# A change to a kernel

A Trainium2 kernel in raw Bass. Each change is traced through the code before it is run; then its result is given, and at the end why.

## The inputs

From the reference program:

~~~python
D_MODEL = 1024
BATCH = 1
SEQ = 512
DEPTH = 1
DEC_BATCH = 8
DEC_SEQ = 8
PAST_LEN = 1024
PAGE_SIZE = 128
N_HEADS = 16
N_KV_HEADS = 4
HEAD_DIM = D_MODEL // N_HEADS
GROUP = N_HEADS // N_KV_HEADS
WINDOW = 128
ATTN_BLOCK = WINDOW
D_ATTN = N_HEADS * HEAD_DIM
D_KV = N_KV_HEADS * HEAD_DIM
REC_HEADS = 8
REC_DK = 128
REC_DV = D_MODEL // REC_HEADS
D_REC_K = REC_HEADS * REC_DK
D_REC_V = REC_HEADS * REC_DV
REC_CHUNK = 64
D_FF = 4 * D_MODEL
N_MOD = 6
EPS = 1e-6
MASK_VALUE = -1e30
IN_SIZES = (D_ATTN, D_KV, D_KV, D_REC_K, D_REC_K, D_REC_V, D_REC_V, D_MODEL, D_MODEL)
IN_COLS = sum(IN_SIZES)
kernel_name = 'hybrid_swa_sink_alibi_hgrn2_adaln_step'
_drawn_inputs = setup_inputs
def setup_inputs(seed: int = 0) -> dict:
    key = jax.random.key(seed)
    ks = jax.random.split(key, 22)
    w_buf = min(WINDOW, PAST_LEN)
    def nrm(k, shape, scale):
        return jax.random.normal(k, shape, jnp.float32) * scale
    return {
        'x_prompt': nrm(ks[0], (BATCH, SEQ, D_MODEL), 1.0),
        'x_sample': nrm(ks[1], (DEC_BATCH, DEC_SEQ, D_MODEL), 1.0),
        'cache_win_k': nrm(ks[2], (DEPTH, DEC_BATCH, w_buf, N_KV_HEADS, HEAD_DIM), 1.0),
        'cache_win_v': nrm(ks[3], (DEPTH, DEC_BATCH, w_buf, N_KV_HEADS, HEAD_DIM), 1.0),
        'state_hgrn': nrm(ks[4], (DEPTH, DEC_BATCH, REC_HEADS, REC_DK, REC_DV), 0.3),
        'c_prompt': nrm(ks[5], (BATCH, D_MODEL), 1.0),
        'c_sample': nrm(ks[6], (DEC_BATCH, D_MODEL), 1.0),
        'norm_mix': 1.0 + nrm(ks[7], (DEPTH, D_MODEL), 0.02),
        'norm_mlp': 1.0 + nrm(ks[8], (DEPTH, D_MODEL), 0.02),
        'w_ada': nrm(ks[9], (DEPTH, D_MODEL, N_MOD * D_MODEL), 0.5 * D_MODEL ** -0.5),
        'b_ada': nrm(ks[10], (DEPTH, N_MOD * D_MODEL), 0.02),
        'w_in': nrm(ks[11], (DEPTH, D_MODEL, IN_COLS), D_MODEL ** -0.5),
        'attn_sinks': nrm(ks[12], (DEPTH, N_HEADS), 0.5),
        'hgrn_lb_logits': nrm(ks[13], (DEPTH, D_REC_K), 0.5),
        'hgrn_norm': 1.0 + nrm(ks[14], (DEPTH, D_REC_V), 0.02),
        'w_out': nrm(ks[15], (DEPTH, D_MODEL, D_MODEL), D_MODEL ** -0.5),
        'w_up': nrm(ks[16], (DEPTH, D_MODEL, D_FF), D_MODEL ** -0.5),
        'w_down': nrm(ks[17], (DEPTH, D_FF, D_MODEL), D_FF ** -0.5),
        'final_norm': 1.0 + nrm(ks[18], (D_MODEL,), 0.02),
    }
def setup_inputs(seed=0):
    import zlib
    import numpy as np
    out = dict(_drawn_inputs(seed))
    spreads = {}
    factors = {'state_hgrn': 8.0,
     'norm_mix': 2.82,
     'norm_mlp': 6.358,
     'attn_sinks': 29.853,
     'hgrn_norm': 8.0,
     'final_norm': 8.563}
    for name, (base, spread) in spreads.items():
        noise = np.random.default_rng([zlib.crc32(name.encode()), seed]).standard_normal(out[name].shape)
        drawn = base * np.exp(spread * noise) if base else spread * noise
        out[name] = __import__('jax').numpy.asarray(drawn.astype(out[name].dtype))
    for name, factor in factors.items():
        out[name] = (out[name] * factor).astype(out[name].dtype)
    return out
~~~

## The kernel

This version passes the check below. Parts that the changes do not touch are left out, as marked.

~~~python
import concourse.bass as bass
from concourse import mybir
from contextlib import ExitStack
F32 = mybir.dt.float32
F32R = mybir.dt.float32r
U8 = mybir.dt.uint8
ALU = mybir.AluOpType
ACT = mybir.ActivationFunctionType
AX = mybir.AxisListType
P = 128
DM = 1024
KT = DM // P
# ... lines 13 to 15 left out
TOK = SEQ + SMP
HALF = TOK // 2
# ... lines 18 to 24 left out
UC = 256
# ... lines 26 to 30 left out
MASK = (NL - 1) * HALF + TOK
# ... lines 32 to 40 left out
def units():
# ... lines 42 to 57 left out
    out += [("up", 0), ("up", 1)]
    for g in range(1, 8):
        out += [("up", 2 * g), ("up", 2 * g + 1), ("dn", 2 * g - 2), ("dn", 2 * g - 1)]
    return out + [("dn", 14), ("dn", 15)]
UNITS = units()
NTILES = dict(ada=1, v=5, ri=5, dn=4)
READER = dict(ada="dve", k="act", v="act", q="act", rf="act", ri="act", ga="act", gr="act", up="act",
              rq="tanh", rg="tanh", out="dve", dn="dve")
CHUNKS = dict(ada=1, v=2, ri=2, dn=2)
SUMMED = 4
CG = 32
FRONT = 8
ADA = [u for u, x in enumerate(UNITS) if x[0] == "ada"]
LATE = [u for u, x in enumerate(UNITS) if x[0] == "ada" and x[1] >= 20]
MID = [u for u in ADA if u >= FRONT and u not in LATE]
RING = [u for u in range(FRONT, len(UNITS)) if u not in ADA]
SLOT = {u: n % 2 for n, u in enumerate(RING)}
# ... lines 75 to 81 stand in the diff
WX = ["S3", "S2", "S4"]
TX = ["T2", "T1", "T3", "T4"]
class Tile:
    def __init__(self, t, u, kind, i, n, split, pair):
        self.t, self.u, self.kind, self.i, self.n, self.split, self.pair = t, u, kind, i, n, split, pair
        self.half = None
def halved(tiles_):
    out = tiles_[:-4]
    for x, h in [(x, h) for h in range(2) for x in tiles_[-4:]]:
        y = Tile(len(out), x.u, x.kind, x.i, x.n, x.split, (out[-1].pair + 1) % 2)
        y.half = h
        out.append(y)
    return out
def parts(x):
    if x.u in SEVEN:
        return 0 if x.n else len(PRODUCTS)
    return 1 if x.half is not None else CHUNKS.get(x.kind, 4)
def tiles():
    order, u = [], 0
    while u < len(UNITS):
        mine = [(u, n) for n in range(NTILES.get(UNITS[u][0], 2))]
# ... lines 103 to 107 left out
    out, splits, turn = [], [u for u, (kind, _) in enumerate(UNITS) if kind != "ada"], 0
    for u, n in order:
        kind, i = UNITS[u]
        split = None if kind == "ada" else splits.index(u)
        if u in MID:
            out.append(Tile(len(out), u, kind, i, n, split, (turn + 1) % 2))
        elif u < FRONT:
            out.append(Tile(len(out), u, kind, i, n, split, 4 + u % 4))
        elif kind == "v" and n < 2:
            out.append(Tile(len(out), u, kind, i, n, split, 2 + n))
        elif u in LATE:
            out.append(Tile(len(out), u, kind, i, n, split, 6 + i % 2))
        elif u in SEVEN:
            out.append(Tile(len(out), u, kind, i, n, split, 8 + n))
        else:
            out.append(Tile(len(out), u, kind, i, n, split, turn % 2))
            turn += 1
    return halved(out)
TILES = tiles()
SPLITS = [u for u, (kind, _) in enumerate(UNITS) if kind != "ada"]
CUTS = [len(PIECES) if u in SEVEN else 4 for u in SPLITS]
LAST = {u: max(x.t for x in TILES if x.u == u) for u in range(len(UNITS))}
FINAL = [x for x in TILES if x.kind == "dn" and x.i >= 14]
FINAL_K = [4 * (x.i - 14) + x.n for x in FINAL]
FINAL_COLS = {None: slice(0, TOK), 0: slice(0, 2 * P), 1: slice(2 * P, TOK)}
COPIES = [sum(2 - (x.half == 0) for x in FINAL[:j]) for j in range(len(FINAL) + 1)]
# ... lines 134 to 146 stand in the diff
AW = 2 * P + 2
def prep_slots():
    for s in range(PREP):
        yield [("a_score", s), ("a_max", s)]
def attention_slots():
    for s in range(PREP, STEPS + 3):
        ev = []
        if PREP + 1 <= s < STEPS + 1:
            ev += [("a_scale", s - 1)]
        if s < STEPS:
            ev += [("a_score", s), ("a_max", s)]
# ... lines 158 to 179 left out
def walk():
    first = {}
    for x in TILES:
        first.setdefault((x.kind, x.i), x.t)
    def spread(slots, begin, end):
        slots, chunks = list(slots), [(x.t, c) for x in TILES[begin:end] if x.u not in MID for c in range(parts(x))]
        for n, ev in enumerate(slots):
# ... lines 187 to 192 left out
        return x.kind in ("q", "rq") and first["q", 1] <= x.t < first["ga", 0]
    yield ("front",)
    k_tile = TILES[first["k", 0]]
    late = [x for x in TILES if x.u in LATE]
# ... lines 197 to 202 left out
    pairs = [TILES[p:p + 2] for p in range(0, FRONT, 2)]
# ... lines 204 to 211 left out
    yield ("load", AFTER[SPLITS[0]])
# ... lines 213 to 233 left out
    for x in TILES[FRONT:]:
# ... lines 235 to 242 left out
        if x.kind == "up" and x.i == 0 and x.n == 0:
            yield ("hi", x.split + 1)
            yield ("lo", x.split + 1, 0)
            yield ("finish_stats", 1)
            yield from product(late[0])
            yield from product(late[1])
            yield ("modulate", 1, 0)
            yield from sums(late[0])
            yield ("modulate", 1, 2)
            yield from sums(late[1])
        for c in range(parts(x)):
            if x is not k_tile or c == 3:
                yield ("mm", x, c)
            at_ = x.n * parts(x) + c
            if squared is not None and at_ == 0:
                yield ("low", squared, 0)
            elif squared is not None and at_ == 2:
# ... lines 260 to 264 left out
            if guest and c == 2:
                yield ("ada_sum", guest)
                yield ("evac", guest)
                if guest.u != MID[-1]:
                    yield ("load_mid", MID[MID.index(guest.u) + 1])
            if x.kind == "up" and x.i == 0 and x.n == 0 and c < 3:
                if c:
                    yield from sums(late[c + 1])
                if c < 2:
                    yield from product(late[c + 2])
                    yield ("modulate", 1, 2 * c + 4)
# ... lines 276 to 285 stand in the diff
                yield ("relu", squared)
            elif squared is not None and at_ == 1:
                yield ("squared", squared)
            if merging and c in (0, 2):
                yield ("merge", merging, c // 2)
                merging = None if c else merging
            at = x.n * parts(x) + c if x.half != 1 else 4
            if (x.kind, x.i) != ("up", 0) and x.split + 1 < len(SPLITS) and at < CUTS[x.split + 1]:
                if at == 0:
                    yield ("hi", x.split + 1)
                yield ("lo", x.split + 1, at)
                if at == CUTS[x.split + 1] - 1 and SPLITS[x.split + 1] in AFTER:
                    yield ("load", AFTER[SPLITS[x.split + 1]])
# ... lines 299 to 307 left out
        if x.u in SEVEN:
# ... lines 309 to 327 left out
        if x.kind == "rg":
            merging = x
            if x.t == LAST[x.u] and x.i == 3:
# ... lines 331 to 339 left out
        if x in FINAL:
            turning = FINAL.index(x)
# ... lines 342 to 348 left out
def program(nc, a, o):
# ... lines 350 to 352 left out
    with ctx:
# ... lines 354 to 365 left out
        part = [sb(f"part{i}", [P, UC]) for i in range(2)]
# ... lines 367 to 376 left out
        rb = sb("rb", [P, TOK])
        tmp = [sb(f"tmp{i}", [P, TOK]) for i in range(4)]
# ... lines 379 to 383 left out
        def stage(*tensors):
            st, out = ExitStack(), []
            for name, shape, *dt in tensors:
                out.append(sb(name, shape, *(dt or [F32]), st))
            st.close()
            return out
        ZS = [2 * TOK, 2 * TOK, 2 * TOK, 5 * UC]
        (xn, cn, cgate, vrow, *ada) = stage(
            ("xn", [P, TT + 1, DM]), ("cn", [NSEQ, DM]), ("cgate", [NSEQ, DM]), ("vrow", [NVEC, P]),
            *[(f"ada{i}", [P, UW]) for i in range(FRONT)])
        (xhat0,) = stage(("xhat0", [P, KT, TOK]))
        (Kc, levels_f, _, KcT, Qblk, _, Vc, biasP, dist, pr0, pr1, probsT, qT, kT, V, biasS, mid) = stage(
            ("Kc", [P, NB, KV * HD]), ("levels_f", [P, MASK]),
            ("gap0", [P, sum(ZS) - NB * KV * HD - MASK]),
            ("KcT", [P, NB, 2, P]), ("Qblk", [P, 2, NB, P]), ("gap1", [P, sum(ZS) - 4 * NB * P]),
            ("Vc", [P, NB, KV * HD]), ("biasP", [P, 2, AW]), ("dist", [P, 2, 2 * P]),
            ("pr0", [P, 2, AW]), ("pr1", [P, 2, AW]), ("probsT", [P, 512]),
            ("qT", [P, KT, TOK]), ("kT", [P, 4, TOK]), ("V", [P, TT + 1, KV * HD]), ("biasS", [P, P + 2 + 120]),
            ("mid", [P, UW]))
        probs = [pr0[:], pr1[:], rb[:, 0:2 * AW].rearrange("p (e c) -> p e c", e=2)]
        g_names = []
        for s in range(2):
            g_names += [(f"l{s}", [P, 2, TOK]), (f"kr{s}", [P, 2, TOK]), (f"qs{s}", [P, 2, TOK]), (f"rv{s}", [P, TT + 1, UC])]
        (l0, kr0, qs0, rv0, l1, kr1, qs1, rv1, orec, D, eD, qe0, qe1, ke0, ke1, att0, att1, osc, g0, g1, khT, S, S0, S1, vblk, qs_) = stage(
            *g_names, ("orec", [P, KT, TOK]), ("D", [P, TOK + QUADS]), ("eD", [P, TOK + QUADS]),
            ("qe0", [P, TOK + CG // 2]), ("qe1", [P, TOK + CG // 2]), ("ke0", [P, TOK + SMP]), ("ke1", [P, TOK + SMP]),
            ("att0", [P, TOK]), ("att1", [P, TOK]), ("osc", [P, TOK]), ("g0", [P, DECAY[P] + TT]), ("g1", [P, DECAY[P] + TT]),
            ("khT", [P, TT + 1, P]), ("S", [P, TT, P]), ("S0", [P, NB, P]), ("S1", [P, NB, P]), ("vblk", [SMP, NB // 2, P]), ("qs_", [P, 2, P]))
# ... lines 412 to 425 stand in the diff
        PS = ctx.enter_context(nc.psum_tensor("PS", [P, 8, 512], F32))
        A = [PS[:, 4 + i, :] for i in range(4)]
        s_const = sem("s_const")
        s_x = sem("s_x")
        s_cache, s_tables = sem("s_cache"), sem("s_tables")
        s_raw = [sem(f"s_raw{i}") for i in range(2)]
        s_spill = sem("s_spill")
        s_back = sem("s_back")
        s_s0 = sem("s_s0")
        s_state_out = sem("s_state_out")
        s_win = sem("s_win")
# ... lines 437 to 465 left out
        s_sq2, s_ahi, s_alo = sem("s_sq2"), sem("s_ahi"), sem("s_alo")
        s_tx, s_thi, s_tlo = sem("s_tx"), sem("s_thi"), sem("s_tlo")
        s_sum, s_prod, s_kept, s_freed, s_added, s_rhi, s_rlo = (sem(n) for n in ("s_sum", "s_prod", "s_kept", "s_freed", "s_added", "s_rhi", "s_rlo"))
# ... lines 469 to 474 left out
            def done(ins, s=None, by=1):
                s = own if s is None else s
                seen[s] = seen.get(s, 0) + by
                ins.then_inc(s, by)
                eng.wait_ge(s, seen[s])
            return done
        def pair_of(x):
            return PS[:, 2 * x.pair:2 * x.pair + 2, 0:HALF]
        def square(k):
            return tmp[k % 4] if k else rb
# ... lines 485 to 496 left out
        def weights(x, part, k, c0, cols=P):
            w = wR[split_index(x.split)]
            width = 512 if x.kind == "dn" else UC
            return w[:, part, k * width + c0:k * width + c0 + cols]
        def blocks(t, m, w):
            return t[:, 0:w].rearrange("p (a m) -> p a m", m=m)
        def decay(r, m, w):
            return G[r % 2][:, DECAY[m]:DECAY[m] + w // m].rearrange("p (a two) -> p a two", two=2)
        def cut(t, b):
            k, m = 4 * (int(b[1]) - 1), P * (int(b[0]) - 1)
            return t.rearrange("p (k c) -> p k c", c=UC)[:, k:k + 4, m:m + P]
        def columns(t):
            return t[:, 0:4 * P].rearrange("p (k c) -> p k c", c=P)
        def summed(b):
            return tmp[2 if b == "S3" else 3]
        def piece(n, b):
# ... lines 513 to 531 stand in the diff
            n = 2 * x.i + x.n
            return (n // 4 % 2) * 4 + n % 4
        def raw_loads(u):
            return sum(16 for v in RING if v <= u and SLOT[v] == SLOT[u])
        def sample(s):
            hp, b = ORDER[s - PREP]
            return b if hp is None else None
        def prompt_step(s):
            hp, n = ORDER[s - PREP]
            return hp, n, hp // 2, (0, 1) if n else (1,)
        block = ctx.enter_context(nc.Block())
        @block.sync
        def _(sp):
# ... lines 545 to 547 left out
            def load(u):
                kind, i = UNITS[u]
                if u in BEFORE:
                    sp.wait_ge(s_lo, cuts(SPLITS.index(BEFORE[u]) + 1))
                s = s_raw[SLOT[u]]
                dst = raw[SLOT[u]][:].rearrange("p (k c) -> p k c", c=UC)
                if kind == "dn":
                    g, half = divmod(i, 2)
                    src = a["w_down"][0][g * 512:(g + 1) * 512, half * 512:(half + 1) * 512]
                    dst = raw[SLOT[u]][:].rearrange("p (k c) -> p k c", c=512)
                elif kind == "out":
                    src = a["w_out"][0][:, i * UC:(i + 1) * UC]
                elif kind == "up":
# ... lines 561 to 564 left out
                sp.dma_start(dst, src.rearrange("(k p) c -> p k c", p=P)).then_inc(s, 16)
            def front_loads():
# ... lines 567 to 569 left out
                for u in range(FRONT):
                    at = UNITS[u][1] * UC
# ... lines 572 to 576 left out
            def load_mid(u):
                n = MID.index(u)
                sp.wait_ge(s_mm, LAST[MID[n - 1]] + 1 if n else FRONT)
                at = UNITS[u][1] * UC
# ... lines 581 to 596 left out
            for ev, *x in walk():
# ... lines 598 to 617 left out
                elif ev == "g_start":
                    r = x[0]
                    if r == 0:
                        sp.wait_ge(s_win, (2 + 2 * NB) * 16)
                        sp.wait_ge(s_otc, STEPS - PREP)
                        sp.wait_ge(s_mm, LAST[MID[-1]] + 1)
# ... lines 624 to 634 left out
                elif ev == "evac" and x[0].kind == "rg" and x[0].t == LAST[x[0].u] and x[0].i == 3:
# ... lines 636 to 640 left out
                    for i, u in enumerate(LATE):
                        at = UNITS[u][1] * UC
                        sp.dma_start(late[i][:].rearrange("p (k c) -> p k c", c=UC),
# ... lines 644 to 656 left out
        def _(pe):
# ... lines 658 to 678 left out
            def stats(n, half=None):
                if n == 2:
                    pe.wait_ge(s_acc, 2 * SUMMED + ADDED.index((half, SUMMED)) + 1)
# ... lines 682 to 684 left out
                    for k, src in [(0, rb)] + [(k, square(k)) for k in range(SUMMED + 1, KT)]:
                        if k:
                            j = max(j for j, x in enumerate(FINAL) if (x.half, FINAL_K[j]) == (half, k))
# ... lines 688 to 695 left out
                for k, src in [(0, rb)] + [(k, square(k)) for k in range(SUMMED + 1, KT)]:
                    if k:
                        pe.wait_ge(s_sq, n * KT + k + 1)
                    for h in range(2):
                        mm = pe.matmul(PS[:, stats_bank(n) + h, 0:HALF], ones[:], src[:, h * HALF:(h + 1) * HALF], start=(k == 0), stop=(k == KT - 1))
                mm.then_inc(s_stat, 1)
            def product(x, c):
                j = SEVEN.index(x.u)
                wa, tb, i, start = PRODUCTS[c]
                bank = bank_of(x, i)
                pe.wait_ge(s_lo, cuts(x.split, PIECES.index(wa) + 1))
                if j == 0 and c == 0:
                    pe.wait_ge(s_dve_free, count_read(LAST[LATE[-1]], "dve"))
# ... lines 709 to 716 stand in the diff
                elif c == 3:
                    if j:
                        pe.wait_ge(s_added, 3 * j)
                else:
# ... lines 721 to 727 stand in the diff
                    if tb in TX:
                        t = [tR[:, TX.index(tb), part, k * HALF:(k + 1) * HALF] for part in range(2)]
                    else:
                        kk, h = 4 * (int(tb[0]) - 1), int(tb[1]) - 1
                        t = [hR[:, part, (kk + k) * TOK + h * HALF:(kk + k) * TOK + (h + 1) * HALF] for part in range(2)]
                    for n, (l, r) in enumerate(((0, 0), (0, 1), (1, 0))):
                        mm = pe.matmul(bank[:, 0:HALF], w[l], t[r], start=(start and k == 0 and n == 0), stop=(k == 3 and n == 2), skip_group_check=True)
                if c == len(PRODUCTS) - 1:
                    mm.then_inc(s_mm, 2)
                else:
                    mm.then_inc(s_prod, 1)
            def tile_part(x, c):
                if x.u in SEVEN:
# ... lines 741 to 743 left out
                if c == 0:
                    y = FREED[x.t]
                    if y is not None:
                        reader = READER[y.kind]
                        pe.wait_ge(dict(act=s_act_free, dve=s_dve_free, tanh=s_tused)[reader], count_read(y.t, reader))
                    if x.kind == "ada" and x.u < FRONT:
                        pe.wait_ge(s_ada[x.u], 16)
                    elif x.u in LATE:
                        pe.wait_ge(s_late[LATE.index(x.u)], 16)
                    elif x.kind == "ada":
                        pe.wait_ge(s_mid, 16 * (MID.index(x.u) + 1))
                    elif x.n == 0:
                        pe.wait_ge(s_lo, cuts(x.split + 1))
                if x.kind == "ada":
                    w = ada[x.u] if x.u < FRONT else late[LATE.index(x.u)] if x.u in LATE else mid
# ... lines 759 to 763 left out
                if x.kind in ("v", "ri"):
                    for k in range(4 * c, 4 * c + 4):
                        lhs = [hR[:, part, k * TOK + x.n * P:k * TOK + (x.n + 1) * P] for part in range(2)]
                        for n, (l, w) in enumerate(((0, 0), (0, 1), (1, 0))):
# ... lines 768 to 772 left out
                if (x.kind, x.i) in JOINT:
# ... lines 774 to 776 left out
                    if c == 0 and y is not None:
                        pe.wait_ge(dict(act=s_act_free, dve=s_dve_free, tanh=s_tused)[READER[y.kind]], count_read(y.t, READER[y.kind]))
                    for k in (2 * c, 2 * c + 1):
                        pe.wait_ge(s_hlo, (KT if x.kind == "up" else 0) + k + 1)
                        for m in range(2):
                            for h in range(2):
                                for n, (w, r) in enumerate(((0, 0), (0, 1), (1, 0))):
                                    rhs = hR[:, r, k * TOK + h * HALF:k * TOK + (h + 1) * HALF]
                                    mm = pe.matmul(PS[:, 2 * ((x.pair + m) % 2) + h, 0:HALF], weights(x, w, k, m * P), rhs,
                                                   start=(k == 0 and n == 0), stop=(k == KT - 1 and n == 2))
                    if c == 3:
                        mm.then_inc(s_mm, 2)
                    return
                if x.half is not None:
                    h, ks, col = x.half, range(4), x.n * P
                elif x.kind == "dn":
                    h, ks, col = c, range(4), x.n * P
                else:
                    h, ks, col = c // 2, range(4 * (c % 2), 4 * (c % 2) + 4), x.n * P
                last = KT - 1 if x.kind != "dn" else 3
                for k in ks:
# ... lines 798 to 807 stand in the diff
                        if x.i == 0 and x.n == 0 and h == 0:
                            pe.wait_ge(s_mix, 2 * k + 2)
                        rhs = [actR[:, k, part, h * HALF:(h + 1) * HALF] for part in range(2)]
                    else:
                        rhs = [hR[:, part, k * TOK + h * HALF:k * TOK + (h + 1) * HALF] for part in range(2)]
                    for n, (w, r) in enumerate(((0, 0), (0, 1), (1, 0))):
                        size = HALF if x.half is None else FINAL_COLS[h].stop - FINAL_COLS[h].start
                        mm = pe.matmul(PS[:, 2 * x.pair + h, 0:size], weights(x, w, k, col), rhs[r],
                                       start=(k == 0 and n == 0), stop=(k == last and n == 2))
                if c == parts(x) - 1:
                    mm.then_inc(s_mm, 1)
            def ada_sum(x):
                n = ADA.index(x.u)
                pe.wait_ge(s_part, n + 1)
                for m in range(2):
                    mm = pe.matmul(ada_banks(x)[1][:, m * NSEQ:(m + 1) * NSEQ], part[n % 2][:, m * P:(m + 1) * P], collect[:], start=True, stop=True)
                mm.then_inc(s_asum, 1)
            def a_score(s):
                if s >= 1:
                    pe.wait_ge(s_max, s)
                if s < PREP:
                    if s == 0:
                        pe.wait_ge(s_cache, 2 * 16)
                        pe.wait_ge(s_dve_free, FRONT)
                        pe.wait_ge(s_act_free, count_read(LAST[UNITS.index(("v", 0))], "act"))
# ... lines 833 to 848 left out
                if hp % 2 == 0 and n == 0:
                    pe.wait_ge(s_act_free, count_read(LAST[UNITS.index(("q", hp // 2))], "act"))
# ... lines 851 to 897 left out
            def g_level(r, l):
# ... lines 899 to 916 left out
                if m < NT:
                    mm = pe.matmul(blocks(bank[:, SEQ // 2:HALF], m, SMP // 2), k[:, SEQ:TOK + SMP],
# ... lines 919 to 965 left out
            def g_norm(r):
                pe.wait_ge(s_osq, r + 1)
                for h in range(2):
                    mm = pe.matmul(A[2 + h][:, 0:HALF], ones[:], ATT[r % 2][:, h * HALF:(h + 1) * HALF], start=True, stop=True)
                mm.then_inc(s_ost, 1)
            def y_turn(j):
# ... lines 972 to 975 left out
                for n, i in enumerate(range(TT) if half is None else (2 * half, 2 * half + 1)):
# ... lines 977 to 1014 left out
        def _(act):
# ... lines 1016 to 1018 left out
                if not seen["logs"]:
                    act.preload_act_table_set("natural_log_exp_and_others")
                seen["logs"] = True
            def hi(n, q):
                u = SPLITS[n]
                if q == 0:
                    act.wait_ge(s_raw[SLOT[u]], raw_loads(u))
                    if n >= 2:
                        act.wait_ge(s_mm, LAST[SPLITS[n - 2]] + 1)
                if u in SEVEN:
                    b = PIECES[q]
# ... lines 1030 to 1036 stand in the diff
                cols = slice(q * UW // 4, (q + 1) * UW // 4)
                done(act.activation(wR[split_index(n)][:, 0, cols], raw[SLOT[u]][:, cols], ACT.Copy), s_hi)
            def halve(c):
                act.wait_ge(s_tx, c + 1)
                done(act.activation(tR[:, c, 0, :], tF[:, c, 1, :], ACT.Copy), s_thi)
            def seven(x, c):
                j = SEVEN.index(x.u)
                if c == 1:
                    return
                if c == 5:
                    act.wait_ge(s_added, 3 * j + 3)
                    done(act.activation(kept(x, 0)[:], kept(x, 0)[:], ACT.Relu))
                    squares_of(x, 0)
                    return
                if c == 6:
# ... lines 1052 to 1063 stand in the diff
                j = SEVEN.index(x.u)
                act.wait_ge(s_mm, x.t + 1)
                act.wait_ge(s_added, 3 * j + 2)
                done(act.activation(halves_of(x, 1)[0], bank_of(x, 0)[:, 0:HALF], ACT.Relu), s_freed)
                done(act.activation(halves_of(x, 1)[1], halves_of(x, 1)[1], ACT.Relu))
            def squares_of(x, n):
                i = 2 * x.i + n
                if i >= 8:
                    act.wait_ge(s_mm, LAST[UNITS.index(("dn", 2 * (i // 4 - 2) + 1))] + 1)
                t = kept(x, n)[:]
                done(act.activation(t, t, ACT.Square))
                done(act.activation(actR[:, i // 4 % 2 * 4 + i % 4, 0, :], t, ACT.Copy), s_rhi)
# ... lines 1076 to 1091 left out
            def last_squares(j):
# ... lines 1093 to 1096 left out
                if k > SUMMED:
                    act.wait_ge(s_acc, 2 * SUMMED + ADDED.index((None, k - 4)) + 1)
                if x.half != 0:
                    act.wait_ge(s_x2, KT + sum(y.half != 0 for y in FINAL[:j + 1]))
# ... lines 1101 to 1104 left out
            def rms(bank, size, signal):
                for h in range(2):
                    done(act.activation(rb[:, h * HALF:(h + 1) * HALF], PS[:, bank + h, 0:HALF], ACT.Ln, scale=1.0 / size, bias=eps[:, 0:1]))
                done(act.activation(rb[:], rb[:], ACT.Exp, scale=-0.5), signal)
# ... lines 1109 to 1124 left out
            def modulate(n, k0):
                sh, sc = (0, KT) if n == 0 else (3 * KT, 4 * KT)
                for k in (k0, k0 + 1):
# ... lines 1128 to 1131 left out
                    h = xhat1[:, k, :] if n else tmp[k % 4]
# ... lines 1133 to 1135 left out
            def evac(x):
                if READER[x.kind] == "dve":
# ... lines 1138 to 1140 left out
                if x.kind == "k":
                    done(act.activation(halves(kT[HD:P, 2 + x.n, :]), PS[0:HD, 2 * x.pair:2 * x.pair + 2, 0:HALF], ACT.Copy))
                    done(act.activation(halves(kT[0:HD, 2 + x.n, :]), PS[HD:P, 2 * x.pair:2 * x.pair + 2, 0:HALF], ACT.Copy))
# ... lines 1144 to 1146 left out
                elif x.kind in ("v", "ri"):
                    rows = P if x.n < TT else SMP
                    dst = V if x.kind == "v" else RV[x.i % 2]
                    done(act.activation(dst[0:rows, x.n, :], PS[0:rows, 2 * x.pair, 0:UC], ACT.Copy), s_act_free)
                elif x.kind == "rf":
# ... lines 1152 to 1155 left out
                        act.wait_ge(s_kr, n - 1)
                    done(act.activation(halves(tmp[x.n][:]), src, ACT.Sigmoid), s_act_free)
                    seen["logs"] = False
                    if x.n == 1:
                        logs_and_exps()
                elif x.kind in ("rq", "ga", "gr", "rg"):
                    n = seen["tanh"]
                    seen["tanh"] += 1
                    if n >= 2:
                        act.wait_ge(s_tused, n - 1)
                    s = s_act_free if x.kind in ("ga", "gr") else s_tanh
# ... lines 1167 to 1176 stand in the diff
                r = 2 * i + e
                logs_and_exps()
                if r >= 4:
                    act.wait_ge(s_D, r - 3)
                done(act.activation(L[i % 2][:, e, :], tmp[e][:], ACT.Ln, scale=omlb[:, r:r + 1], bias=lbe[:, r:r + 1]), s_ln)
            def a_exp(s):
                act.wait_ge(s_max, s + 1)
                m, p = small[:, s % 4], probs[s % 3]
                first, heads = (P - SMP, 1) if sample(s) is not None else (prompt_step(s)[3][0] * P, 2)
                for e in range(heads):
                    t = p[:, e, first:2 * P + 1]
# ... lines 1188 to 1228 left out
            def final(half):
                act.wait_ge(s_yc, COPIES[1 + max(j for j, x in enumerate(FINAL) if x.half == half)])
                for i in (2 * half + 1,):
                    done(act.activation(ysb[:, i, :], ysb[:, i, :], ACT.Copy, scale=rbt[:, i:i + 1]), s_y[i])
            for ev, *x in walk():
# ... lines 1234 to 1265 left out
                elif ev == "halve":
                    halve(*x)
# ... lines 1268 to 1276 left out
        def _(dve):
# ... lines 1278 to 1283 left out
            def front():
# ... lines 1285 to 1296 left out
                done(dve.tensor_tensor(lb[:], lo, lo, ALU.subtract), s_dve_front)
# ... lines 1298 to 1305 left out
                done(dve.tensor_tensor(lb[:], omlb[:], omlb[:], ALU.subtract))
# ... lines 1307 to 1315 left out
            def ada_part(x):
                n = ADA.index(x.u)
# ... lines 1318 to 1320 left out
                done(dve.tensor_copy(part[n % 2][:], ada_banks(x)[0]), s_part)
# ... lines 1322 to 1325 left out
            def modulate(n, k0):
                sh, sc = (0, KT) if n == 0 else (3 * KT, 4 * KT)
                def normalise(k):
                    if k < KT:
                        done(dve.tensor_tensor(xhat[n][:, k, :], xT[:, k, :], rb[:], ALU.mult), s_xr)
                if n == 0:
                    scale_vectors(0, k0)
                if k0 == 0:
                    dve.wait_ge(s_rb, n + 1)
                    if n:
                        dve.wait_ge(s_state_out, 32 * RH)
                        dve.wait_ge(s_mm, max(x.t for x in TILES if x.kind == "rg") + 1)
                    normalise(0)
                for k in (k0, k0 + 1):
                    if k >= 4 and n == 0:
                        dve.wait_ge(s_hlo, n * KT + k - 3)
                    hs = per_seq(xhat1[:, k, SEQ:TOK] if n else tmp[k % 4][:, SEQ:TOK])
# ... lines 1343 to 1345 left out
            def hi(n):
                u = SPLITS[n]
                dve.wait_ge(s_raw[SLOT[u]], raw_loads(u))
                done(dve.tensor_copy(wR[split_index(n)][:, 0, :], raw[SLOT[u]][:]), s_hi, 4)
            def lo(n, q):
                w = wR[split_index(n)]
                if n == 0:
                    done(dve.tensor_tensor(w[:, 1, :], raw[SLOT[SPLITS[n]]][:], w[:, 0, :].bitcast(F32), ALU.subtract), s_lo, 4)
                    return
                if SPLITS[n] in SEVEN:
                    sums(n, q)
                dve.wait_ge(s_hi, cuts(n, q + 1))
                if SPLITS[n] in SEVEN:
                    src, dst = piece(n, PIECES[q])
                    done(dve.tensor_tensor(dst[1], src, dst[0].bitcast(F32), ALU.subtract), s_lo)
                    return
                cols = slice(q * UW // 4, (q + 1) * UW // 4)
                done(dve.tensor_tensor(w[:, 1, cols], raw[SLOT[SPLITS[n]]][:, cols], w[:, 0, cols].bitcast(F32), ALU.subtract), s_lo)
            def combine():
                dve.wait_ge(s_hhi, 2 * KT)
                done(dve.tensor_tensor(combined("T1"), tokens_of("12"), tokens_of("11"), ALU.subtract))
                done(dve.tensor_tensor(combined("T2"), tokens_of("22"), combined("T1"), ALU.subtract))
                done(dve.tensor_tensor(combined("T4"), tokens_of("21"), combined("T2"), ALU.subtract), s_tx, 2)
                done(dve.tensor_tensor(combined("T3"), tokens_of("22"), tokens_of("12"), ALU.subtract), s_tx, 2)
            def halve(c):
                dve.wait_ge(s_thi, c + 1)
                done(dve.tensor_tensor(tR[:, c, 1, :], tF[:, c, 1, :], tR[:, c, 0, :].bitcast(F32), ALU.subtract), s_tlo)
            def sums(n, q):
                u = SPLITS[n]
                w = raw[SLOT[u]][:]
                one, three = columns(summed("S1")), columns(summed("S3"))
                if q == 0:
                    dve.wait_ge(s_raw[SLOT[u]], raw_loads(u))
                    done(dve.tensor_tensor(one, cut(w, "21"), cut(w, "22"), ALU.add), s_sum)
                    done(dve.tensor_tensor(three, cut(w, "11"), cut(w, "21"), ALU.subtract), s_sum)
                elif q == 3:
                    done(dve.tensor_tensor(one, one, cut(w, "11"), ALU.subtract), s_sum)
                elif q == 5:
                    done(dve.tensor_tensor(one, cut(w, "12"), one, ALU.subtract), s_sum)
            def seven(x, c):
                j = SEVEN.index(x.u)
                if c == 1:
                    to, add, copies = halves_of(x, 0)[0], bank_of(x, 1)[:, 0:HALF], 1
                elif c == 5:
# ... lines 1390 to 1392 left out
                    to, add, copies = halves_of(x, 0)[1], bank_of(x, 2)[:, 0:HALF], 2
# ... lines 1394 to 1398 left out
            def low(x, n):
                i = 2 * x.i + n
                dve.wait_ge(s_rhi, 2 * SEVEN.index(x.u) + n + 1)
                a_ = actR[:, i // 4 % 2 * 4 + i % 4]
                done(dve.tensor_tensor(a_[:, 1, :], kept(x, n)[:], a_[:, 0, :].bitcast(F32), ALU.subtract), s_rlo)
# ... lines 1404 to 1411 left out
            def residual(x, m, gate):
                b0_ = 2 * x.pair
                dve.wait_ge(s_mm, x.t + 1)
                cut = SEQ - HALF
                done(dve.scalar_tensor_tensor(xT[:, m, 0:HALF], PS[:, b0_, 0:HALF], mods[:, gate + m, 0:1], xT[:, m, 0:HALF], ALU.mult, ALU.add))
                done(dve.scalar_tensor_tensor(xT[:, m, HALF:SEQ], PS[:, b0_ + 1, 0:cut], mods[:, gate + m, 0:1], xT[:, m, HALF:SEQ], ALU.mult, ALU.add))
                done(dve.tensor_tensor(per_seq(tmp_s[:]), per_seq(PS[:, b0_ + 1, cut:HALF]), mod_s(gate + m), ALU.mult), s_dve_free)
# ... lines 1419 to 1421 left out
            def evac(x):
                if x.kind == "ada":
                    m = 2 * x.i
                    dve.wait_ge(s_asum, ADA.index(x.u) + 1)
                    done(dve.tensor_tensor(mods[:, m:m + 2, :], ada_banks(x)[1].rearrange("p (m c) -> p m c", c=NSEQ),
                                           vec[:, VN["bada"] + m:VN["bada"] + m + 2].unsqueeze(2).to_broadcast([P, 2, NSEQ]), ALU.add), s_dve_free)
                elif x.kind == "rf":
                    n, e = 2 * x.i + x.n, x.n
                    t = tmp[e]
                    dve.wait_ge(s_act_free, count_read(x.t, "act"))
                    done(dve.tensor_scalar(KR[x.i % 2][:, e, :], t[:], 1.0, nomlb[:, n:n + 1], ALU.subtract, ALU.mult), s_kr)
                elif x.kind in ("rq", "ga", "gr", "rg"):
                    n = seen["tanh"]
                    seen["tanh"] += 1
                    t = tmp[2 + n % 2]
                    if x.kind in ("ga", "gr"):
                        dve.wait_ge(s_act_free, count_read(x.t, "act"))
                    else:
                        dve.wait_ge(s_tanh, sum(TILES[y].kind in ("rq", "rg") for y in TANH[:n + 1]))
                    r = 2 * x.i + x.n
                    if x.kind == "rq":
                        done(dve.scalar_tensor_tensor(halves(QS[x.i % 2][:, x.n, :]), halves(t[:]), 1.0, pair_of(x), ALU.add, ALU.mult), s_tused)
                    elif x.kind == "ga":
                        dve.wait_ge(s_otc, STEPS - PREP)
                        done(dve.scalar_tensor_tensor(attnT[:, r, :], t[:], 1.0, attnT[:, r, :], ALU.add, ALU.mult), s_tused)
                    elif x.kind == "gr":
                        done(dve.scalar_tensor_tensor(orec[:, r, :], t[:], 1.0, orec[:, r, :], ALU.add, ALU.mult), s_tused)
                    else:
                        done(dve.scalar_tensor_tensor(halves(tmp[x.n][:]), halves(t[:]), 1.0, pair_of(x), ALU.add, ALU.mult), s_tused)
                elif x.kind == "up":
                    n = 2 * x.i + x.n
                    if n == 0:
# ... lines 1454 to 1461 stand in the diff
                    residual(x, 2 * x.i + x.n, 2 * KT)
                elif x.half is not None:
                    last_residual(x, FINAL_K[FINAL.index(x)], 5 * KT)
                elif x.kind == "dn":
                    residual(x, 4 * (x.i % 2) + x.n, 5 * KT)
            def q_blocks(i):
                if i == 0:
                    done(dve.memset(Qblk[:].rearrange("p a b c -> p (a b c)"), 0.0))
                    done(dve.memset(V[SMP:P, TT, :], 0.0))
                dve.wait_ge(s_act_free, count_read(LAST[UNITS.index(("q", i))], "act"))
# ... lines 1472 to 1518 left out
            def merge(x, step):
                m, r = tmp[x.n], 2 * x.i + x.n
# ... lines 1521 to 1523 left out
                else:
                    done(dve.tensor_scalar(actR[:, r, 0, :], m[:], 0.5, None, ALU.mult), s_mix)
                    done(dve.scalar_tensor_tensor(actR[:, r, 1, :], m[:], 0.5, actR[:, r, 0, :].bitcast(F32), ALU.mult, ALU.subtract), s_mix)
            def g_diff(r):
# ... lines 1528 to 1536 left out
                done(dve.tensor_tensor(d[:, :, 0], d[:, :, 1], l[:, :, 1], ALU.subtract))
                done(dve.tensor_tensor(d[:, :, 3], d[:, :, 2], l[:, :, 3], ALU.add))
                done(dve.tensor_tensor(D[:, TOK:], l[:, :, 0], d[:, :, 0], ALU.subtract), s_D)
# ... lines 1540 to 1564 left out
            def g_level(r, l):
# ... lines 1566 to 1576 left out
                at = TOK + (l - 1) * HALF
                done(dve.copy_predicated(blocks(att, 2 * m, w)[:, :, m:2 * m], blocks(levels[:, at:at + HALF], m, w // 2), blocks(A[l % 2], m, w // 2)), s_pred)
# ... lines 1579 to 1603 left out
            def g_scale(r):
                dve.wait_ge(s_rbo, r + 1)
                done(dve.scalar_tensor_tensor(orec[:, r, :], osc[:], vec[:, VN["hgrn"] + r:VN["hgrn"] + r + 1], rb[:], ALU.mult, ALU.mult), s_or)
# ... lines 1607 to 1619 left out
            for ev, *x in walk():
# ... lines 1621 to 1649 left out
                elif ev == "halve":
                    halve(*x)
# ... lines 1652 to 1674 left out
        def _(pool):
            done = ordered(pool, s_pool)
            def squares(n, k):
                if 0 < k <= SUMMED:
                    pool.wait_ge(s_sq, n * KT + k + 1)
                    done(pool.tensor_tensor(rb[:], rb[:], square(k)[:], ALU.add), s_acc)
            def last_squares(j):
                x, k = FINAL[j], FINAL_K[j]
                cols = FINAL_COLS[x.half]
                if 0 < k <= SUMMED:
                    pool.wait_ge(s_sq, 2 * KT + j + 1)
                    done(pool.tensor_tensor(rb[:, cols], rb[:, cols], square(k)[:, cols], ALU.add), s_acc)
            def modulate(n, k0):
                for k in (k0, k0 + 1):
                    pool.wait_ge(s_hhi, n * KT + k + 1)
                    cols = slice(k * TOK, (k + 1) * TOK)
                    h = xhat1[:, k, :] if n else tmp[k % 4][:]
# ... lines 1692 to 1701 stand in the diff
                        squares(0, k)
                elif ev == "stats":
                    squares(*x)
                elif ev == "last_squares":
                    last_squares(*x)
                elif ev == "modulate":
                    modulate(*x)
                elif ev == "evac":
                    evac(*x)
def constants():
    import numpy as np
# ... lines 1713 to 1723 left out
    lv = np.zeros((P, NL - 1, HALF), np.float32)
    s = np.arange(P)
    for l, m in enumerate(LEVELS[1:]):
        tt = np.arange(TOK if m < NT else SEQ).reshape(-1, 2 * m)[:, m:].ravel()
        for c, t_ in enumerate(tt):
# ... lines 1729 to 1765 left out
~~~

## The check

Each version is built for the chip and then run in the instruction-level simulator with its race detector on. The run must end, and the outputs must be finite and agree with the reference within bounds. A version can fail by a data race, a semaphore race, a deadlock, NaN or inf, wrong values, a read of memory that it has not written, or a refusal by the build. The simulator fills memory that was never written with NaN and refuses most reads of bytes that still belong to an earlier tile.

## Change 1, to the kernel above

~~~diff
--- before.py
+++ after.py
@@ -75,7 +75,7 @@
 BEFORE = {u: RING[n - 2] for n, u in enumerate(RING) if n >= 2}
 AFTER = {u: RING[n + 2] for n, u in enumerate(RING) if n + 2 < len(RING)}
 JOINT = (("k", 0), ("up", 0))
-SEVEN = [u for u, x in enumerate(UNITS) if x[0] == "up" and x[1] >= 2]
+SEVEN = [u for u, x in enumerate(UNITS) if x[0] == "up" and x[1] >= 3 and x[1] % 2]
 PRODUCTS = [("11", "11", 0, True), ("12", "21", 1, True), ("S2", "T2", 0, False), ("S1", "T1", 2, True),
             ("S3", "T3", 0, False), ("S4", "22", 2, False), ("22", "T4", 0, False)]
 PIECES = ["11", "12", "S1", "S3", "S2", "22", "S4"]
@@ -134,13 +134,14 @@
 ADDED = [(x.half, k) for x, k in zip(FINAL, FINAL_K) if 0 < k <= SUMMED]
 def cuts(n, q=0):
     return sum(CUTS[:n]) + q
+PLAIN = [x.t for x in TILES if x.kind == "up" and x.u not in SEVEN]
 TANH = [x.t for x in TILES if x.kind in ("rq", "ga", "gr", "rg")]
 FREED = {x.t: max((y for y in TILES[:x.t] if y.pair == x.pair), key=lambda y: y.t, default=None) for x in TILES}
 GUEST = {x.t + 1: x for x in TILES if x.u in MID}
 def count_read(t, reader):
     if reader == "tanh":
         return TANH.index(t) + 1
-    return sum(READER[x.kind] == reader for x in TILES[:t + 1])
+    return sum(READER[x.kind] == reader and x.u not in SEVEN for x in TILES[:t + 1])
 PREP = 4
 ORDER = [(hp, n) for hp in range(4) for n in range(TT)] + [(None, b) for b in range(NB)] + [(hp, n) for hp in range(4, 8) for n in range(TT)]
 STEPS = PREP + len(ORDER)
@@ -276,10 +277,10 @@
                 yield ("lo", x.split + 1, c + 1)
                 if c == 2:
                     yield ("load", AFTER[SPLITS[x.split + 1]])
-            if x.kind == "up" and x.i == 0 and x.n == 0 and c == 3:
+            if x.kind == "up" and x.i == 1 and at_ == 0:
                 yield ("combine",)
-            if x.kind == "up" and x.i == 1 and x.n == 0:
-                yield ("halve", c)
+            if x.kind == "up" and x.i == 1 and 2 <= at_ < 6:
+                yield ("halve", at_ - 2)
             if x.u in SEVEN:
                 yield ("seven", x, c)
             if squared is not None and at_ == 0:
@@ -412,14 +413,11 @@
         L, KR, QS, RV = [l0, l1], [kr0, kr1], [qs0, qs1], [rv0, rv1]
         QE, KE, ATT, G = [qe0, qe1], [ke0, ke1], [att0, att1], [g0, g1]
         (_, levels) = stage(("gap4", [P, 24600]), ("levels", [P, MASK], U8))
-        (actR, tR, *wx0, xhat1) = stage(("actR", [P, KT, 2, TOK], F32R), ("tR", [P, 4, 2, 4 * HALF], F32R),
-                                        *[(f"wx0_{b}", [P, 2, 4 * P], F32R) for b in WX[:2]], ("xhat1", [P, KT, TOK]))
-        (_, _, _, *wx1, kept1) = stage(("gap5", [P, KT * 2 * TOK]), ("gap6", [P, 4 * 2 * 4 * HALF]), ("gap8", [P, 2 * 2 * 4 * P]),
-                                       *[(f"wx1_{b}", [P, 2, 4 * P], F32R) for b in WX + ["late"]], ("kept1", [P, TOK]))
-        KEPT = [tmp[0:2], [rb, kept1]]
+        (actR, tR, xhat1) = stage(("actR", [P, KT, 2, TOK], F32R), ("tR", [P, 4, 2, 4 * HALF], F32R), ("xhat1", [P, KT, TOK]))
+        (_, _, *wX, kept0, kept1) = stage(("gap5", [P, KT * 2 * TOK]), ("gap6", [P, 4 * 2 * 4 * HALF]),
+                                          *[(f"wx_{b}", [P, 2, 4 * P], F32R) for b in WX], ("kept0", [P, TOK]), ("kept1", [P, TOK]))
         (_, tF) = stage(("gap7", [P, KT * 2 * TOK]), ("tF", [P, 4, 2, 4 * HALF]))
         (_, *late) = stage(("gap3", [P, KT * 2 * TOK]), *[(f"late{i}", [P, UW]) for i in range(len(LATE))])
-        wX = {SPLITS.index(SEVEN[0]) % 2: [*wx0, wx1[3]], SPLITS.index(SEVEN[1]) % 2: wx1[0:3]}
         xhat = [xhat0, xhat1]
         (_, ysb) = stage(("gap2", [P, KT * 2 * TOK]), ("ysb", [P, TT + 1, DM]))
         xw = xhat1
@@ -513,19 +511,19 @@
             u = SPLITS[n]
             w = wR[split_index(n)]
             if b in WX:
-                dst = [columns(wX[n % 2][WX.index(b)][:, part, :]) for part in range(2)]
+                dst = [columns(wX[WX.index(b)][:, part, :]) for part in range(2)]
             else:
                 dst = [cut(w[:, part, :], "21" if b == "S1" else b) for part in range(2)]
             return (columns(summed(b)) if b[0] == "S" else cut(raw[SLOT[u]][:], b)), dst
         def bank_of(x, i):
-            return A[(0 if x.i % 2 == 0 else 3) if i == 0 else i]
+            return A[(3, 1, 2)[i]]
         def tokens_of(b):
             k, h = 4 * (int(b[0]) - 1), int(b[1]) - 1
             return xhat1[:, k:k + 4, h * HALF:(h + 1) * HALF]
         def combined(b):
             return tF[:, TX.index(b), 1, :].rearrange("p (k c) -> p k c", c=HALF)
         def kept(x, n):
-            return KEPT[x.i % 2][n]
+            return (kept0, kept1)[n]
         def halves_of(x, n):
             return kept(x, n)[:, 0:HALF], kept(x, n)[:, HALF:TOK]
         def act_tile(x):
@@ -709,8 +707,8 @@
                 if j == 0 and tb in TX:
                     pe.wait_ge(s_tlo, TX.index(tb) + 1)
                 if c == 0:
-                    if j >= 2:
-                        pe.wait_ge(s_freed, j - 1)
+                    if j:
+                        pe.wait_ge(s_freed, j)
                 elif c == 1:
                     if j:
                         pe.wait_ge(s_added, 3 * j - 2)
@@ -721,7 +719,7 @@
                     pe.wait_ge(s_kept, 4 * j + {2: 1, 4: 2, 5: 3, 6: 4}[c])
                 for k in range(4):
                     if wa in WX:
-                        w = [wX[x.split % 2][WX.index(wa)][:, part, k * P:(k + 1) * P] for part in range(2)]
+                        w = [wX[WX.index(wa)][:, part, k * P:(k + 1) * P] for part in range(2)]
                     else:
                         m, kk = {"11": (0, 0), "12": (0, 4), "S1": (1, 0), "22": (1, 4)}[wa]
                         w = [weights(x, part, kk + k, m * P) for part in range(2)]
@@ -798,10 +796,11 @@
                     if x.kind == "dn":
                         slot_ = (x.i // 2 % 2) * 4 + k
                         if x.n == 0 and h == 0 and x.i % 2 == 0:
-                            if 4 * (x.i // 2) + k < 2 * UNITS[SEVEN[0]][1]:
-                                pe.wait_ge(s_alo, k + 1)
+                            of = UNITS.index(("up", 2 * (x.i // 2) + k // 2))
+                            if of in SEVEN:
+                                pe.wait_ge(s_rlo, 2 * SEVEN.index(of) + k % 2 + 1)
                             else:
-                                pe.wait_ge(s_rlo, 4 * (x.i // 2) + k + 1 - 2 * UNITS[SEVEN[0]][1])
+                                pe.wait_ge(s_alo, PLAIN.index(LAST[of] - 1 + k % 2) + 1)
                         tokens = slice(h * HALF, (h + 1) * HALF) if x.half is None else FINAL_COLS[x.half]
                         rhs = [actR[:, slot_, part, tokens] for part in range(2)]
                     elif x.kind == "out":
@@ -1030,7 +1029,7 @@
                     src, dst = piece(n, b)
                     if b[0] == "S":
                         act.wait_ge(s_sum, 4 * SEVEN.index(u) + ["S1", "S3", "S2", "S4"].index(b) + 1)
-                    if u == SEVEN[1] and b in WX or u == SEVEN[0] and b == "S4":
+                    if u == SEVEN[0] and b in WX:
                         act.wait_ge(s_tx, 4)
                     done(act.activation(dst[0], src, ACT.Copy), s_hi)
                     return
@@ -1052,12 +1051,10 @@
                     return
                 bank = bank_of(x, PRODUCTS[c][2])
                 act.wait_ge(s_prod, 6 * j + c + 1)
-                if j == 0:
-                    act.wait_ge(s_alo, 2 * x.i)
-                elif j >= 2 and c == 0:
-                    act.wait_ge(s_rlo, 2 * j - 3)
-                elif j >= 2 and c == 3:
-                    act.wait_ge(s_rlo, 2 * j - 2)
+                if j and c == 0:
+                    act.wait_ge(s_rlo, 2 * j - 1)
+                elif j and c == 3:
+                    act.wait_ge(s_rlo, 2 * j)
                 dst = {0: (0, 0), 2: (0, 1), 3: (1, 0), 4: (1, 1)}[c]
                 done(act.activation(halves_of(x, dst[0])[dst[1]], bank[:, 0:HALF], ACT.Copy), s_kept)
             def relu(x):
@@ -1167,10 +1164,10 @@
                     done(act.activation(halves(tmp[2 + n % 2][:]), src, ACT.Tanh, scale=0.5), s)
                     seen["logs"] = False
                 elif x.kind == "up":
-                    n = 2 * x.i + x.n
+                    n = PLAIN.index(x.t)
                     if n >= 2:
                         act.wait_ge(s_alo, n - 1)
-                    t = tmp[n % 2][:]
+                    t = tmp[x.n][:]
                     done(act.activation(halves(t), src, ACT.Relu), s_act_free)
                     done(act.activation(t, t, ACT.Square), s_sq2)
             def log_gate(i, e):
@@ -1454,8 +1451,8 @@
                         dve.wait_ge(s_mm, max(y.t for y in TILES if y.kind == "out") + 1)
                     if n >= 8:
                         dve.wait_ge(s_mm, LAST[UNITS.index(("dn", 2 * (n // 4 - 2) + 1))] + 1)
-                    dve.wait_ge(s_sq2, n + 1)
-                    done(dve.tensor_copy(actR[:, act_tile(x), 0, :], tmp[n % 2][:]), s_ahi)
+                    dve.wait_ge(s_sq2, PLAIN.index(x.t) + 1)
+                    done(dve.tensor_copy(actR[:, act_tile(x), 0, :], tmp[x.n][:]), s_ahi)
                 elif x.kind == "out":
                     if x.i == 0 and x.n == 0:
                         dve.wait_ge(s_back, 16)
@@ -1692,10 +1689,9 @@
                     done(pool.tensor_tensor(hR[:, 1, cols], h, hR[:, 0, cols].bitcast(F32), ALU.subtract), s_hlo)
             def evac(x):
                 if x.kind == "up":
-                    n = 2 * x.i + x.n
-                    pool.wait_ge(s_ahi, n + 1)
+                    pool.wait_ge(s_ahi, PLAIN.index(x.t) + 1)
                     a_ = actR[:, act_tile(x)]
-                    done(pool.tensor_tensor(a_[:, 1, :], tmp[n % 2][:], a_[:, 0, :].bitcast(F32), ALU.subtract), s_alo)
+                    done(pool.tensor_tensor(a_[:, 1, :], tmp[x.n][:], a_[:, 0, :].bitcast(F32), ALU.subtract), s_alo)
             for ev, *x in walk():
                 if ev == "norm":
                     for k in range(KT):
~~~

### Trace

1. Hunks, in order.
- `SEVEN` shrinks from up 2..15 to up 3, 5, ..., 15 (7 units).
- `PLAIN` is new, and `count_read` skips `SEVEN` tiles.
- `combine` moves to up 1, at_ 0. `halve` moves to at_ 2..5.
- Staging: one set `wX`, plus `kept0` and `kept1`. `xhat1` moves down.
- `piece`, `bank_of` and `kept` lose their parity. Bank 0 of a product is always `A[3]`.
- PE: `s_freed` wait becomes j. `wX` has no split index. dn waits choose `s_rlo` or `s_alo` by unit.
- ACT: the `s_tx` gate covers `SEVEN[0]` pieces in `WX`. `s_rlo` waits become 2j-1 and 2j.
- ACT, DVE and Pool plain evacuation counts by `PLAIN` and uses `tmp[x.n]`.

2. Unit order: up 0, up 1, up 2, up 3, dn 0, dn 1, up 4, up 5, dn 2, dn 3, and so on to dn 15. With up 3 at split n, up 5 is n+4, so all seven units have one parity. Is a `wX` buffer overwritten while still read? `hi` for up 5 waits `s_mm` for `LAST[SPLITS[n - 2]] + 1`, which is dn 1. PE matmuls finish in program order, so up 3's products are done. The same holds for up 15 against up 13.

3. Layout in fp32 words. `actR` takes 8*2*576 = 9216 and `tR` 4*2*4*288 = 9216, so `xhat1` now starts at 18432 and ends at 23040. The gaps put `wX` at 18432..21504, `kept0` at ..22080 and `kept1` at ..22656. The old layout ended at 25152, so space shrinks.

4. Does `wX` or `kept` clobber `xhat1` while it is read? `combine` reads it on DVE and raises `s_tx` to 4 with its last op. ACT's `hi` for `SEVEN[0]` waits `s_tx` 4 on S1, S3, S2 or S4 as far as `b in WX` reaches; the first WX write is S3. Pool also reads `xhat1` for `s_hlo`. PE waits all 16 of `s_hlo` in up 0, and ACT waits `s_mm` past up 1 before any up 3 piece, so that read is ordered too. The `kept` writes come in `seven`, after all seven `hi` pieces in ACT order.

5. Does the lower `xhat1` hit live recurrent buffers? L, KR, QS and RV end at 9472, `orec` at 14080, and `ke1` at 17984. Then come `att0`, `att1` to 19136, `osc` to 19712, then `g0`. So 18432..20480 newly covers part of `att0`, then `att1`, `osc`, `g0`, `g1` and part of `khT`. The writer is `normalise` on DVE in modulate 1, after `s_state_out` and the last rg `s_mm`. The last readers are PE in `g_norm` (leading to `s_ost`, then `s_rbo`) and DVE in `g_scale`, which waits `s_rbo`. The gr gating needs `orec` complete on DVE before rg and merge, so these reads precede it. Closed as far as printed.

6. `combine` now runs later. Its `tF` target 9216..18432 overlaps `late` (9216..17408). Product `late[3]` is traced during up 0, c 1, before it on each engine, so a later place only widens the distance. `at_` for up 1 runs 0..7, so `halve` gets 0, 1, 2, 3 once each. `s_tx` goes 2 then 4, and thresholds 1 to 4 are met. `s_tlo` reaches 4, and PE needs it only in up 3.

7. `CUTS` and slots of work. Up 2 has 4+4 parts, so `at` reaches 7 and all 7 pieces of up 3 are issued. Up 3 has 7 parts and dn 0 needs 4. dn 1 to up 4 needs 4, with at 0..7. The raw reload is issued at the last cut each time, so none is missed.

8. `count_read`: plain up tiles raise `s_act_free` once each through the Relu; `SEVEN` tiles never do. `FREED` of a dn or plain tile looks only at pairs 0 and 1, while `SEVEN` tiles hold pairs 8 and 9. Excluding them makes count and increments equal. Turn parity is unchanged, since each even unit adds two turns.

9. Bank 7 for every j. At j=0 PE waits for the last late evacuation. At j=1 it waits `s_freed` 1, raised by `relu` of up 3, traced at dn 0 at_ 0. Can that cycle? `relu` needs `s_mm` of up 3 and `s_added` 2, both earlier, so no. At j=6 it waits 6, raised in dn 10. Banks 5 and 6 keep the `s_added` waits 3j-2 and 3j.

10. `kept` reuse. At j=1, c 0 waits `s_rlo` 1 (low of `kept0`), and c 3 waits 2. At j=6 these are 11 and 12. Low for up 3 runs in dn 0, long before. The removed `s_alo` wait protected `tmp[0:2]`, which `kept` no longer uses.

11. Plain evacuation: `PLAIN.index` runs 0..17. For up 2, n=0 the index is 4, and ACT waits `s_alo` 3, meaning up 1 n=0 has left `tmp[0]`. DVE waits `s_sq2` 5 and Pool `s_ahi` 5. Up 14 gives 16 and 17, with `s_alo` waits 15 and 16. `tmp[2]` and `tmp[3]` stay for the sums.

12. Does dn wait on something later? dn 0 needs up 0 and up 1: `s_alo` 1..4. dn 2 needs up 2 (`s_alo` 5, 6) and up 3 (`s_rlo` 1, 2), all earlier than up 5. dn 14 needs `s_alo` 17, 18 and `s_rlo` 13, 14, available after low in dn 12. No cycle appears. `LAST[of] - 1` assumes two adjacent tiles; the ordering lines for that are left out.

13. `actR` slots: up 3 fills 6 and 7 on ACT after `s_mm` passes out. Up 4 fills slots 0, 1 with DVE waiting dn 1. Up 5 has i=10, 11 and ACT waits dn 1. Pool's lo write follows `s_ahi`. All are SBUF operands, legal for each engine.

14. `xw = xhat1` now overlaps `wX`, `kept0` and `kept1`. Its writers are left out, but FINAL tiles' `s_mm` follows the `s_rlo` 14 wait and up 15's products, so a write behind a FINAL tile is ordered.

15. No fault is found. The riskiest new access is the write of `wX` and `kept0` over `xhat1`, closed by `act.wait_ge(s_tx, 4)` with the `s_mm` wait in `hi`. The remaining doubt lies in left-out lines that use `xw` or the tile order. The forecast is a pass.

Verdict before the run: it passes the check (chance of passing: 85 in 100).

### Result

The version passed the check. It also gave the right result on a Trainium2 chip.

## Why change 1 passed

A near version deadlocked:

~~~text
DeadlockException: Deadlock detected!
simulate(): machine quiescent with 14 timeline(s) still parked — deadlock:
  Core 0: PE waits for ACT, ACT waits for PE.
  Core 0: PE is stuck at I-6351 (EventSemaphore, just before kernel.py:814): s_act_free (Sem113) is 67 and must be >= 68. ACT I-10662 (Activation, kernel.py:1171) would add 1, but comes 12 instructions after I-10640, where ACT is stuck; 9 more instructions would add to it.
  Core 0: ACT is stuck at I-10640 (Activation, kernel.py:1037): s_mm (Sem112) is 127 and must be >= 131. PE I-6378 (Ma
~~~

From that version to this one:

~~~diff
--- before.py
+++ after.py
@@ -142,5 +142,5 @@
     if reader == "tanh":
         return TANH.index(t) + 1
-    return sum(READER[x.kind] == reader for x in TILES[:t + 1])
+    return sum(READER[x.kind] == reader and x.u not in SEVEN for x in TILES[:t + 1])
 PREP = 4
 ORDER = [(hp, n) for hp in range(4) for n in range(TT)] + [(None, b) for b in range(NB)] + [(hp, n) for hp in range(4, 8) for n in range(TT)]
~~~

The change interleaves plain up units with seven-product units. Plain up tiles add to `s_act_free` through their Relu. Tiles in `SEVEN` signal `s_freed`, `s_rhi` and others, never `s_act_free`. The wait for a reused PSUM pair is a count over tiles, so it must skip them: `READER[x.kind] == reader and x.u not in SEVEN`.

The near version lacks only that condition, so every ACT count past up 3 is too high by two for each `SEVEN` unit before the counted tile. The first tile it hurts is likely dn 2's first, which reuses the pair of up 4's first tile. The right count there is 66, and the near version asks for 68. Up 4's two tiles bring the semaphore to 67, as the message shows. The 68th increment is the next plain Relu, likely up 6's. On ACT it comes 12 instructions after a stuck instruction, likely up 6's first `hi`, which needs `s_mm` 131. `s_mm` is 127, and dn 2's four tiles make up the difference. PE therefore waits for ACT and ACT for PE.

The kernel before the change had the same uncorrected count. There every up unit from up 2 on was in `SEVEN`, so no later tile asked for an ACT count beyond up 1.

The rule comes from the code: a threshold may count only tiles for which that semaphore is incremented. The message confirms it.

The trace in hindsight. Step 8 decided it: it found that `SEVEN` tiles never raise `s_act_free` and that excluding them makes count and increments equal. It ran no numbers there.

Step 4 names one piece too many in "waits `s_tx` 4 on S1, S3, S2 or S4": `WX` is `["S3", "S2", "S4"]`, so S1 has no such wait. Its qualifier about `b in WX`, and its next clause, that the first `WX` write is S3, are right.

The other recounted figures hold: the staging offsets, `PLAIN` 0 to 17, and `s_rlo` 11 and 12 at j=6.

Steps 5, 12 and 14 rested partly on left-out lines: the recurrent readers, the tile order and the writers of `xw`. The simulator pass settles those for the simulator, and the chip's right result is a separate observation.

To carry over. When a change moves some tiles between a common release semaphore and other signals, check that every function computing its thresholds counts exactly the tiles for which it is still incremented, starting with the first ordinary tile after a moved one.
